# A change to a kernel

A Trainium2 kernel in raw Bass. Each change is traced through the code before it is run; then its result is given, and at the end why.

## The inputs

From the reference program:

~~~python
D_MODEL = 1024
BATCH = 1
SEQ = 128
DEPTH = 2
DEC_BATCH = 1
DEC_SEQ = 512
PAST_LEN = 128
GRID_W = 64
HEAD_DIM = 64
MLA_HEADS = 6
MLA_Q_LORA = 256
MLA_KV_LORA = 128
MLA_NOPE = 64
MLA_ROPE = 32
MLA_V = 64
NA_HEADS = 4
NA_WIN_ROWS = 8
NA_WIN_COLS = 16
GQA_HEADS = 6
GQA_KV_HEADS = 2
MIX_W = MLA_HEADS * MLA_V + NA_HEADS * HEAD_DIM + GQA_HEADS * HEAD_DIM
D_FF = -(-8 * D_MODEL // (3 * 256)) * 256
ROPE_THETA = 10000.0
Q_BLOCK = 128
EPS = 1e-6
NEG_INF = -1e30
OFF_CKV = MLA_Q_LORA
OFF_KROPE = OFF_CKV + MLA_KV_LORA
OFF_NA = OFF_KROPE + MLA_ROPE
OFF_GQA = OFF_NA + 3 * NA_HEADS * HEAD_DIM
OFF_GK = OFF_GQA + GQA_HEADS * HEAD_DIM
OFF_GV = OFF_GK + GQA_KV_HEADS * HEAD_DIM
IN_COLS = OFF_GV + GQA_KV_HEADS * HEAD_DIM
kernel_name = 'hybrid_mla_natten_gqa_diffusion_step'
~~~

The reference program's inputs, by name, type and shape:

~~~text
x_prompt: float32 [1, 128, 1024]
x_sample: float32 [1, 512, 1024]
cache_mla_ckv: float32 [1, 2, 128, 128]
cache_mla_krope: float32 [1, 2, 128, 32]
cache_na_k: float32 [1, 2, 128, 4, 64]
cache_na_v: float32 [1, 2, 128, 4, 64]
cache_gqa_k: float32 [1, 2, 128, 2, 64]
cache_gqa_v: float32 [1, 2, 128, 2, 64]
c: float32 [1, 1024]
c_ctx: float32 [1024]
w_ada: float32 [2, 1024, 6144]
b_ada: float32 [2, 6144]
norm_mix_g: float32 [2, 1024]
norm_ffn_g: float32 [2, 1024]
w_in: float32 [2, 1024, 1824]
mla_q_norm_g: float32 [2, 256]
mla_kv_norm_g: float32 [2, 128]
w_q_up: float32 [2, 256, 576]
w_kv_up: float32 [2, 128, 768]
na_rpb: float32 [2, 4, 15, 31]
gqa_q_norm_g: float32 [2, 64]
gqa_k_norm_g: float32 [2, 64]
w_out: float32 [2, 1024, 1024]
w_gate: float32 [2, 1024, 2816]
w_up: float32 [2, 1024, 2816]
w_down: float32 [2, 2816, 1024]
final_norm_g: float32 [1024]
~~~

## The kernel

This version passes the check below. Parts that the changes do not touch are left out, as marked.

~~~python
from contextlib import ExitStack
import concourse.bass as bass
from concourse import mybir
F32 = mybir.dt.float32
F32R = mybir.dt.float32r
ALU = mybir.AluOpType
ACT = mybir.ActivationFunctionType
AX = mybir.AxisListType
P = 128
DM = 1024
KD = DM // P
LAT, CTX, T = 512, 128, 640
HALF = T // 2
NT = T // P
DEPTH = 2
# ... lines 16 to 22 left out
IN_COLS = OFF_NA + 768
G_CHUNKS = 4
IC = 6
ICW = IN_COLS // IC
QW = 576
FB = 2816 // 256
NADA = 48
ADA1 = 16
RING2 = 3
SLOTS = 4
GATE = list(range(40, NADA))
REST = list(range(ADA1, GATE[0]))
REST_AT = [[0, 0, 4, 9, 14, 19, 24], [0, 0, 5, 10, 15, 20, 24]]
NEXT = list(range(ADA1)) + GATE
THREE = (3, 5, 7, 10)
AHEAD = [NEXT[2 * b - 2 + sum(t < b for t in THREE):2 * b + sum(t <= b for t in THREE)] if b else [] for b in range(FB)]
ORDER = [list(range(ADA1, NADA)), NEXT + REST]
HF_DVE = (0, 4, 7)
QB = FB - 1
A11, S3, S2, S1, A22, A12, S4 = range(7)
PRODUCTS = [(0, A11, "B11", True), (1, S2, "t2", True), (2, S3, "T3", True), (3, S1, "t1", True),
            (0, A12, "B21", False), (2, A22, "T4", False), (3, S4, "B22", False)]
# ... lines 45 to 50 stand in the diff
WIN = 713
MLA_SCALE = 96.0 ** -0.5
HD_SCALE = 0.125
HEADS = [("na", h) for h in range(4)] + [("mla", h) for h in range(6)] + [("gqa", h) for h in range(6)]
# ... lines 55 to 74 left out
    kind, h = HEADS[g]
    return (h // 3, h % 3 == 0) if kind == "gqa" else (g % 2, True)
def prep_steps(g):
    kind, h = HEADS[g]
# ... lines 79 to 86 left out
def schedule():
    def before_bank7(g):
        steps = [("BM", g)] if HEADS[g][0] == "na" else []
# ... lines 90 to 170 left out
def build(nc, a, out):
    ctx = ExitStack()
    with ctx:
        def sem(name):
            return ctx.enter_context(nc.semaphore(name))
        def sb(name, shape, dt=F32, scope=ctx):
            return scope.enter_context(nc.sbuf_tensor(name, shape, dt))
# ... lines 178 to 180 left out
        still = sb("still", [P, 512], F32R, s0)
        s0.close()
        ada_w = sb("ada_w", [P, 2, DM])
        mod = sb("mod", [P, DEPTH, NADA, 2])
# ... lines 185 to 193 left out
        b_ada = sb("b_ada", [P, DEPTH, NADA])
# ... lines 195 to 210 left out
        ident = sb("ident", [P, P])
# ... lines 212 to 227 left out
        hT = sb("hT", [P, KD, 2, T], F32R)
# ... lines 229 to 234 left out
        dlo = sb("dlo", [P, 2, DM], F32R, s13)
        dhi = sb("dhi", [P, 2, DM], F32R, s13)
# ... lines 237 to 243 left out
        draw = sb("draw", [P, 2, DM], F32, s14)
        s14.close()
        s17 = ExitStack()
        ada_g = sb("ada_g", [P, 2, DM], F32, s17)
# ... lines 248 to 252 left out
        ada_n0 = sb("ada_n0", [P, SLOTS // 2, KD, 2 * P], F32, s2)
        silu_k = sb("silu_k", [P, KD, 2], F32, s2)
        rows = sb("rows", [P, 2, 2 * P], F32, s2)
        sb("pad_z", [P, NT * IN_COLS - 6 * T - SLOTS * DM - 2 * KD - 4 * P], F32, s2)
        silu_c = sb("silu_c", [P, 2, DM], F32, s2)
# ... lines 258 to 260 left out
        sq4 = sb("sq4", [P, 4, T], F32, s9)
# ... lines 262 to 268 left out
        qm = sb("qm", [P, NT, QW])
        sb("z_end", [P, 32])
# ... lines 271 to 276 stand in the diff
        wi_raw = sb("wi_raw", [P, 2, KD, ICW], F32, s4)
        wi = sb("wi", [P, 2, 2, KD, ICW], F32R, s4)
        wq = sb("wq", [P, 2, 2, QW], F32R, s4)
        ada_wq = sb("ada_wq", [P, RING2 - 2, DM], F32, s4)
# ... lines 281 to 289 left out
        ps = ctx.enter_context(nc.psum_tensor("ps", [P, 8, 512], F32))
# ... lines 291 to 299 left out
        silu_ps = sem("silu_ps")
        ada_n_in = [sem(f"ada_n_in{i}") for i in range(SLOTS)]
# ... lines 302 to 307 stand in the diff
        wi_half_ready = sem("wi_half_ready")
        acc_first = sem("acc_first")
        ada_n_ps = sem("ada_n_ps")
        silu_done = sem("silu_done")
        ada_in = [sem(f"ada_in{i}") for i in range(5)]
        ada_done = sem("ada_done")
        coef_done = sem("coef_done")
# ... lines 315 to 320 stand in the diff
        rstd_ready = sem("rstd_ready")
        tn_ready = sem("tn_ready")
# ... lines 323 to 423 left out
        def v_sources(g, q):
# ... lines 425 to 427 left out
            for slot in range(2):
                c0 = NA_V + 64 * (h + slot) if kind == "na" else G_V + 64 * ((h + slot) // 3)
                cc = 64 * (h + slot) if kind == "na" else 64 * ((h + slot) // 3)
                cache = vc_na if kind == "na" else vc_g
# ... lines 432 to 435 left out
        def ring_of(l, t):
            if l and t not in REST:
                return 2, NEXT.index(t)
            return RING2, t - ADA1
# ... lines 440 to 448 left out
        def slot_of(l, t):
            if l == 0 and t >= GATE[0]:
                return (3, 4, 0, 1)[(t - GATE[0]) % 4]
            ring, n = ring_of(l, t)
# ... lines 453 to 458 stand in the diff
            tiles = [(m, u) for m in range(l + 1) for u in ORDER[m]][:dot_at(l, t)]
            return [(m, u) for m, u in tiles if slot_of(m, u) == slot_of(l, t)]
# ... lines 461 to 468 left out
        def window(eng, l, h):
            v = a["rpb"][l, h, :]
            src = bass.AP(tensor=v.tensor, offset=v.offset, ap=[[15, 16], [1, 8], [1, WIN]])
            eng.dma_start(win[:, 0:WIN], src).then_inc(win_in if h else win_first, 16)
        def norm_unit(po, l, u):
# ... lines 474 to 477 left out
            elif kind == "na":
# ... lines 479 to 482 left out
            po.tensor_scalar(t, t, rinv[:, u:u + 1], 1.0, ALU.mult, ALU.mult).then_inc(p_ready, 1)
        def flat(bank):
            return ps[:, bank:bank + 2, :].rearrange("p a b -> p (a b)")
        def h_of(l, nrm, k):
            if nrm:
# ... lines 488 to 499 left out
        def _(sp):
            def quarters(l, m, b, after):
                src = a["gate_q" if m == 0 else "up_q"][l, b]
# ... lines 503 to 506 left out
                sp.dma_start(wraw[:, s + A11:s + S2 + 1], src[0].unsqueeze(1).broadcast_to([P, 3, 512])).then_inc(quarter_in[m], 16)
                if after is not None:
                    sp.wait_ge(product_ps[m], after + 6)
                sp.dma_start(wraw[:, s + S1:s + A22 + 1], src[3].unsqueeze(1).broadcast_to([P, 2, 512])).then_inc(quarter_in[m], 16)
                sp.dma_start(wraw[:, s + A12], src[1]).then_inc(quarter_in[m], 16)
            def down_load(l, b):
                sp.dma_start(draw[:], a["w_down"][l, b * 256:(b + 1) * 256, :].rearrange("(j p) n -> p j n", p=P)).then_inc(down_in, 16)
            def ada_load(l, t):
# ... lines 515 to 519 left out
                sp.dma_start(dst, a["w_adaT"][l, t * P:(t + 1) * P, :]).then_inc(arrived, 16)
            def wi_load(l, c):
                if c >= 2:
                    sp.wait_ge(wi_ready, l * IC + c - 1)
                sp.dma_start(wi_raw[:, c % 2], a["w_in"][l, :, c * ICW:(c + 1) * ICW]
                             .rearrange("(k p) n -> p k n", p=P)).then_inc(wi_in[c % 2], 16)
# ... lines 526 to 534 stand in the diff
                        sp.dma_start(x[:, 4 * i:4 * i + 4, :], a["x"][4 * i * P:4 * (i + 1) * P, :]
                                     .rearrange("(k p) n -> p k n", p=P)).then_inc(x_in[i], 16)
                    first_load(0)
# ... lines 538 to 547 left out
                if l:
                    sp.wait_ge(y_ps, l * XD)
                    sp.wait_ge(silu_done, 2)
                    sp.dma_start(silu_c[:], silu_f[:]).then_inc(cond_in, 16)
# ... lines 552 to 587 left out
                if l + 1 < DEPTH:
                    sp.dma_start(silu_f[:], a["cond"].unsqueeze(0).broadcast_to([P, 2, DM])).then_inc(cond_in, 16)
# ... lines 590 to 633 left out
        def _(pe):
# ... lines 635 to 638 left out
            def token_sums(n, tile, first, last):
                bank = NORM_BANK[n]
                for t in range(NT):
                    m = pe.matmul(ps[:, bank, 2 * t:2 * t + 2], tile[:, t * P:(t + 1) * P], ones[:, 0:2],
                                  start=first and t == 0, stop=last, skip_group_check=True)
                return m
            def spread_rstd(n):
                pe.wait_ge(rstd5_ready, n + 1)
                for t in range(NT):
                    m = pe.matmul(ps[:, 6 + t // 4, (t % 4) * P:(t % 4 + 1) * P], rstd5[:, t:t + 1].broadcast_to([P, P]), ident[:],
                                  start=True, stop=True, skip_group_check=True)
                m.then_inc(rstd_ready, 1)
            def keep_warm(bank, tile, count):
                for _ in range(count):
                    pe.matmul(ps[:, bank, 0:tile.shape[-1]], tile[:, 0:P], tile, start=True, stop=True, skip_group_check=True)
            def end_norm(n):
# ... lines 655 to 665 stand in the diff
                    keep_warm(5, wi[:, 0, 0, 0, :], 18)
            def keep_busy(bank, count):
                for _ in range(count):
                    pe.matmul(ps[:, bank, :], still[:, 0:P], still[:], start=True, stop=True, skip_group_check=True)
# ... lines 670 to 673 left out
            def misc_step(l, what, g):
# ... lines 675 to 680 left out
                if (what, g) == ("Kpe", 4):
                    keep_busy(1, 3)
# ... lines 683 to 690 left out
                if what == "Qa" or (what == "Ka" and kind != "mla") or what in ("Qb", "QKb"):
                    ts_ = range(4) if what in ("Qa", "Ka") else [4]
                    for t in ts_:
                        o0 = (t % 4) * P
                        if kind == "mla":
                            m = pe.transpose(ps[0:96, 7, o0:o0 + P], qm[:, t, h * 96:(h + 1) * 96], ident[:])
                            if what == "QKb" and h < 2:
                                m = pe.transpose(ps[0:96, 7, P:2 * P], z[:, t, OFF_KR - 64:OFF_G], ident[:])
                        else:
                            qc = (NA_Q if kind == "na" else OFF_G) + 64 * h
                            kc = NA_K + 64 * h if kind == "na" else G_K + 64 * (h // 3)
# ... lines 702 to 706 left out
                            m = pe.transpose(ps[0:64, bank, o0:o0 + P], z[:, t, c0:c0 + 64], ident[:])
                            if what == "Qb" and key_slot(g)[1]:
                                m = pe.transpose(ps[0:64, bank, P:2 * P], z[:, t, kc:kc + 64], ident[:])
# ... lines 710 to 717 left out
                elif what == "Kpe":
                    for t in range(4):
                        m = pe.transpose(ps[0:96, bank, t * P:(t + 1) * P], z[:, t, OFF_KR - 64:OFF_G], ident[:])
                else:
                    tiles = [0, 1, 2, 3] if what == "Va" else [4, 5]
                    for n, t in enumerate(tiles):
                        k0 = {4: 640, 5: LAT}.get(t, t * P)
                        src = [wkv[:, q, h * P:(h + 2) * P].rearrange("p (a b) -> p a b", a=2)[:, :, 64:P] for q in range(2)]
                        m = split_mm(ps[:, 7, n * P:(n + 1) * P], ckvT[:, 0, k0:k0 + P], ckvT[:, 1, k0:k0 + P],
                                     src[0], src[1], True, True)
# ... lines 728 to 730 left out
            def latents(l, e):
                if e < 3:
                    for t in range(4):
                        m = pe.transpose(ps[:, latent_bank(e), t * P:(t + 1) * P], z[:, t, e * P:(e + 1) * P], ident[:])
                else:
                    pe.wait_ge(qm_done, l * 2 * NT + 7)
                    for n in range(3):
                        m = pe.transpose(ps[:, latent_bank(e), n * P:(n + 1) * P], z[:, 4, n * P:(n + 1) * P], ident[:])
# ... lines 739 to 750 left out
            def spread_silu():
                pe.wait_ge(silu_k_done, 1)
                pe.wait_ge(ident_in, 16)
                for q in range(2):
                    for k in range(KD):
                        m = pe.matmul(ps[:, 2 * q + k // 4, (k % 4) * P:(k % 4 + 1) * P], silu_k[:, k, q:q + 1].broadcast_to([P, P]),
# ... lines 757 to 785 stand in the diff
                    if k == KD - 1:
                        m.then_inc(z_ps, 1)
            pe.wait_ge(ones_set, 1)
# ... lines 789 to 812 stand in the diff
                    for k in range(KD):
                        first_chunk(l, k)
                for c in range(1, IC):
                    pe.wait_ge(wi_ready, l * IC + c + 1)
                    for t in range(NT):
# ... lines 818 to 820 left out
                        for k in range(KD):
                            m = split_mm(ps[:, n % 6, 0:ICW], hT[:, k, 0, t * P:(t + 1) * P], hT[:, k, 1, t * P:(t + 1) * P],
# ... lines 823 to 832 left out
                keep_busy(2, 6)
# ... lines 834 to 837 left out
                for s in SCHED:
                    if s[0] == "S":
# ... lines 840 to 842 left out
                        if g == 4 and i == 0:
                            keep_busy(1, 3)
# ... lines 845 to 852 left out
                        elif kind == "na":
# ... lines 854 to 869 left out
                        m.then_inc(s_ready, 1)
                        if u < 3:
# ... lines 872 to 879 stand in the diff
                        n = T_AT[s]
                        if mt == 0:
# ... lines 882 to 884 left out
                        a0, a1 = na_range(mt) if kind == "na" else (0, 3)
                        for i in range(a0, a1 + 1):
                            if kind == "na":
# ... lines 888 to 894 left out
                            m = pe.transpose(ps[:, 4 + n % 2, i * P:(i + 1) * P], probs[:, g % 2, i, pos:pos + P], ident[:])
# ... lines 896 to 916 left out
                    elif s[0] == "TP":
# ... lines 918 to 921 left out
                        for slot in range(2):
                            m = pe.transpose(ps[:, 4 + n % 2, slot * P:(slot + 1) * P], probs_p[:, (2 * pair + slot) % 4, :], ident[:])
# ... lines 924 to 944 left out
                def out_product(o, j, k):
                    cols = slice(j * HALF, (j + 1) * HALF)
                    return split_mm(ps[:, 2 + 2 * (o % 3) + j, 0:HALF], wo[:, o % 2, 0, k, :], wo[:, o % 2, 1, k, :],
                                    hT[:, k, 0, cols], hT[:, k, 1, cols], k == 0, k == KD - 1)
# ... lines 949 to 967 left out
                token_sums(n, rstd, True, False)
                pe.wait_ge(first_hi, 3 * l + 1)
                old = whi[:, 7]
# ... lines 971 to 977 stand in the diff
                    cols = slice(hf_ * HALF, (hf_ + 1) * HALF)
                    ll, lh = (v[:, k % 4 * P:(k % 4 + 1) * P] for v in first_slot(w, j, k // 4))
                    return split_mm(ps[:, 4 * j + 2 * w + hf_, 0:HALF], lh, ll, hT[:, k, 0, cols], hT[:, k, 1, cols],
# ... lines 981 to 996 left out
                def moving(name, q, k):
                    if name in ("B11", "B21", "B22"):
                        c0 = HALF if name[2] == "2" else 0
                        return hT[:, k + (4 if name[1] == "2" else 0), q, c0:c0 + HALF]
# ... lines 1001 to 1087 left out
        def _(sc):
            def square(n, x_first, k):
# ... lines 1090 to 1094 left out
                else:
                    if k >= 4:
                        sc.wait_ge(acc_pool, (n // 2 - 1) * (POOLED - 1) + max(1, k - 4))
                    dst = sq4[:, k % 4]
                sc.activation(dst, x[:, k], ACT.Square).then_inc(sq_ready, 1)
# ... lines 1100 to 1103 left out
                sc.activation(wi[:, c % 2, 0], wi_raw[:, c % 2], ACT.Copy).then_inc(wi_hi, 1)
            def rms(n):
                sc.wait_ge(ss_done, n + 1)
# ... lines 1107 to 1116 stand in the diff
                if l or nrm:
                    sc.wait_ge(coef_done, l * 2 + nrm)
                for k in range(KD):
                    if l == 0 and nrm == 0:
# ... lines 1121 to 1124 left out
                    own_hf = h_of(l, nrm, k)
                    out = hT[:, k, 0] if k in HF_DVE else own_hf
                    for q, (c0, c1) in enumerate(((0, LAT), (LAT, T))):
                        i = sc.activation(out[:, c0:c1], tn[:, k % 2, c0:c1], ACT.Identity,
                                          bias=mod[:, l, 24 * nrm + k, q:q + 1], scale=coef[:, nrm, k, q:q + 1])
                    if k in HF_DVE:
                        i.then_inc(h_hi, 1)
                    else:
                        own += 1
# ... lines 1134 to 1140 stand in the diff
                gb, (kb, new_keys) = g % 2, key_slot(g)
                if g >= 2:
                    sc.wait_ge(s_ready, l * UNITS + 5 * (g - 1))
                if kind == "na":
# ... lines 1145 to 1197 left out
            def exponentials(l, u):
# ... lines 1199 to 1204 left out
                if i == 4:
                    if g >= 4:
                        sc.wait_ge(pT_ps, l * TS + T_AT[("TP", g // 2 - 2)] + 1)
                    src, dst = ps[:, bk, 0:P], probs_p[:, g % 4, :]
                elif kind == "na":
                    w = (NA_M[i][1] - NA_M[i][0] + 2) * P
                    src, dst = ps[:, bk, 0:w], probs[:, g % 2, i, 0:w]
                else:
                    src = ps[:, bk:bk + 2, 0:HALF]
                    dst = probs[:, g % 2, i, :].rearrange("p (a b) -> p a b", a=2)
                sign = -1.0 if kind == "na" and i < 4 else 1.0
                sc.activation(dst, src, ACT.Exp, scale=sign, bias=negmax[:, u:u + 1], accum_out=rsum[:, u:u + 1]).then_inc(exp_done, 1)
            for l in range(DEPTH):
                if l == 0:
                    sc.wait_ge(cond_k_in, 16)
                    sc.activation(silu_k[:], silu_k[:], ACT.Silu).then_inc(silu_k_done, 1)
                    for dst, src in ((b_ada, a["b_ada"]), (norm_g, a["norm_g"]), (fin_g, a["fin_g"]), (qn_g, a["qn_g"])):
                        sc.dma_start(dst[:], src).then_inc(const_in, 16)
# ... lines 1223 to 1227 left out
                    j.then_inc(silu_done, 1)
                    def first_square(k):
# ... lines 1230 to 1232 left out
                        sc.activation(sq[:, k % 2], x[:, k], ACT.Square).then_inc(sq_ready, 1)
# ... lines 1234 to 1243 left out
                    for dst, src in ((rope, a["rope"]), (mask, a["mask"])):
                        sc.dma_start(dst[:], src).then_inc(table_in, 16)
# ... lines 1246 to 1254 left out
                for c in range(IC):
                    for t in range(NT):
                        n = c * NT + t
                        sc.wait_ge(z_ps, l * IC * NT + n + 1)
                        sc.activation(z[:, t, c * ICW:(c + 1) * ICW], ps[:, n % 6, 0:ICW], ACT.Copy).then_inc(z_done, 1)
# ... lines 1260 to 1269 left out
                    if c == 3:
                        sc.wait_ge(z_done, l * IC * NT + 2 * NT)
                        for t in range(NT):
                            sc.activation(rstd[:, 0:256], z[:, t, 0:256], ACT.Square, accum_out=stat[:, t, 0:1]).then_inc(act_own, 1)
# ... lines 1274 to 1292 left out
                for s in SCHED:
# ... lines 1294 to 1307 left out
                    elif s[0] == "OL":
                        sc.wait_ge(pv_done, l * TS + T_AT[("TP", s[1])])
                        sc.activation(hT[:, PAIR_TILE[s[1]], 0, 0:LAT], ps[:, 6, :], ACT.Copy).then_inc(o_hi, 1)
                    elif s[0] == "OP":
                        sc.wait_ge(pv_done, l * TS + T_AT[("TP", s[1])] + 1)
                        sc.activation(hT[:, PAIR_TILE[s[1]], 0, LAT:T], ps[:, 7, 0:P], ACT.Copy).then_inc(o_hi, 1)
# ... lines 1314 to 1338 left out
                for o in range(1, KD):
# ... lines 1340 to 1344 left out
                    if o == 1 and l + 1 < DEPTH:
                        sc.wait_ge(cond_in, 16)
                        sc.activation(silu_f[:], silu_f[:], ACT.Silu).then_inc(silu_done, 1)
# ... lines 1348 to 1444 left out
        def _(ve):
# ... lines 1446 to 1464 left out
            def ada_bias(l, t0, t1):
                ve.wait_ge(dots, 2 * dot_at(l, t1 - 1) + 2)
                ve.tensor_tensor(mod[:, l, t0:t1, :], mod[:, l, t0:t1, :],
                                 b_ada[:, l, t0:t1].unsqueeze(2).broadcast_to([P, t1 - t0, 2]), ALU.add).then_inc(ada_done, 1)
            def coefs(l, nrm):
                t0 = 24 * nrm + 8
                ve.wait_ge(ada_done, 2 * l + nrm)
                ve.scalar_tensor_tensor(out=coef[:, nrm], in0=mod[:, l, t0:t0 + KD, :], scalar=1.0,
                                        in1=norm_g[:, l, nrm, :].unsqueeze(2).broadcast_to([P, KD, 2]),
                                        op0=ALU.add, op1=ALU.mult).then_inc(coef_done, 1)
            def add_square(l, k):
                ve.wait_ge(sq_ready, (2 * l + 1) * KD + k + 1)
                if k == 1:
                    ve.tensor_tensor(rstd[:], sq[:, 0], sq[:, 1], ALU.add).then_inc(acc_dve, 1)
                elif k >= 2:
                    ve.wait_ge(acc_dve, l * (KD - 2) + k - 1)
                    ve.tensor_tensor(rstd[:], rstd[:], sq[:, k % 2], ALU.add).then_inc(acc_dve, 1)
# ... lines 1482 to 1489 left out
            def modulated(l, nrm):
                base = l * 2 * KD + nrm * KD
                own = (2 * l + nrm) * len(HF_DVE)
                ve.wait_ge(coef_done, 2 * l + nrm)
                ve.wait_ge(rstd_ready, 2 * l + nrm + 1)
                for k in range(KD + 1):
                    if k < KD:
                        if k >= 2:
                            ve.wait_ge(h_hi, base + k - 1)
                        ve.tensor_tensor(tn[:, k % 2], x[:, k], spread(), ALU.mult).then_inc(tn_ready, 1)
                        if k in HF_DVE:
# ... lines 1501 to 1504 left out
                            for q, (c0, c1) in enumerate(((0, LAT), (LAT, T))):
                                i = ve.tensor_scalar(h_of(l, nrm, k)[:, c0:c1], tn[:, k % 2, c0:c1], coef[:, nrm, k, q:q + 1],
                                                     mod[:, l, 24 * nrm + k, q:q + 1], ALU.mult, ALU.add)
                            i.then_inc(hf_dve, 1)
                    if k >= 1:
                        if k - 1 in HF_DVE:
# ... lines 1511 to 1520 stand in the diff
                                        op0=ALU.add, op1=ALU.mult).then_inc(coef_k, 1)
            def first_modulated():
                def low(k):
# ... lines 1524 to 1526 left out
                    lo(hT[:, k, 1], hf[:, k % 2], hT[:, k, 0]).then_inc(h_ready, 1)
                def wi_half(part, done):
                    lo(wi[:, 0, 1, part], wi_raw[:, 0, part], wi[:, 0, 0, part]).then_inc(done, 1)
                for k in range(1, KD):
                    ve.wait_ge(sq_ready, k + 1)
                    if k == 1:
                        ve.tensor_tensor(rstd[:], sq[:, 0], sq[:, 1], ALU.add).then_inc(acc_first, 1)
                    else:
# ... lines 1535 to 1542 stand in the diff
                    if k == 1:
                        low(0)
                    if k < KD:
                        if k >= 2:
                            ve.wait_ge(h_hi, k - 1)
                        ve.tensor_tensor(tn[:, k % 2], x[:, k], rstd[:], ALU.mult).then_inc(tn_ready, 1)
                        if k in HF_DVE:
# ... lines 1550 to 1552 left out
                            for q, (c0, c1) in enumerate(((0, LAT), (LAT, T))):
                                i = ve.tensor_scalar(hf[:, k % 2, c0:c1], tn[:, k % 2, c0:c1], coef[:, 0, k, q:q + 1],
                                                     mod[:, 0, k, q:q + 1], ALU.mult, ALU.add)
# ... lines 1556 to 1559 left out
                        first_mod(1)
                    if k == 1:
                        ve.wait_ge(wi_hi, 1)
# ... lines 1563 to 1568 stand in the diff
                ve.wait_ge(y_ps, y)
                for hf_, c0, c1, q in ((0, 0, HALF, 0), (1, HALF, LAT, 0), (1, LAT, T, 1)):
                    s0 = c0 - hf_ * HALF
                    i = ve.scalar_tensor_tensor(out=x[:, o, c0:c1], in0=ps[:, banks + hf_, s0:s0 + c1 - c0],
                                                scalar=mod[:, l, part * KD + o, q:q + 1], in1=x[:, o, c0:c1],
                                                op0=ALU.mult, op1=ALU.add)
                i.then_inc(x_done, 1)
            def cached_keys(l, g):
                kind, h = HEADS[g]
                gb, (kb, new_keys) = g % 2, key_slot(g)
                if kind == "na":
                    n, src, r = g, kc_na[0:64, h, :], slice(0, 64)
                elif kind == "gqa" and new_keys:
                    n, src, r = 6 + kb, kc_g[0:64, h // 3, :], slice(0, 64)
                elif kind == "mla" and h < 2:
                    n, src, r = g, kc_pe[64:96, :], slice(64, 96)
# ... lines 1585 to 1587 left out
                if kind == "na" and h == 0:
# ... lines 1589 to 1591 left out
                lo(K[r, kb, 1, LAT:640], src, K[r, kb, 0, LAT:640])
            def misc_lo_part(l, what, g):
# ... lines 1594 to 1597 left out
                if what in ("Qa", "Qb", "QKb"):
# ... lines 1599 to 1603 left out
                    i = ve.scalar_tensor_tensor(out=dst, in0=ps[r, bank, 0:c1 - c0], scalar=scale,
                                                in1=f(Q[r, gb, 0, c0:c1]), op0=ALU.mult, op1=ALU.subtract)
# ... lines 1606 to 1616 left out
                else:
                    pair = g // 2
                    t0, n = (0, 4) if what == "Va" else (4, 2)
                    src = ps[:, 7, 0:n * P].rearrange("p (t a b) -> p t a b", t=n, a=2)
# ... lines 1621 to 1639 left out
            for l in range(DEPTH):
                if l:
                    inverse(2 * l)
                def g_sum(t, squares):
                    ve.wait_ge(gsq, l * NT + t + 1)
                    ve.tensor_reduce(stat[:, t, 2:10], squares.rearrange("p (h d) -> p h d", h=8), AX.X, ALU.add).then_inc(gstat, 1)
                def g_mean():
                    ve.wait_ge(gstat, l * NT + NT)
                    ve.tensor_scalar(stat[:, :, 2:10], stat[:, :, 2:10], 1.0 / 64, EPS, ALU.mult, ALU.add).then_inc(cstat_ms, 1)
                def g_divide(t):
# ... lines 1650 to 1654 left out
                    ve.tensor_tensor(zg, zg, stat[:, t, 2:10].unsqueeze(2).broadcast_to([P, 8, 64]), ALU.mult).then_inc(dve_own, 1)
                def g_gain(t):
                    ve.wait_ge(dve_own, l * NT + t + 1)
                    ve.tensor_tensor(z[:, t, OFF_G:G_V], z[:, t, OFF_G:G_V], g8[:], ALU.mult).then_inc(g_norm, 1)
                if l == 0:
                    first_modulated()
                    ve.wait_ge(silu_done, 1)
                else:
                    modulated(l, 0)
                for c in range(1, IC):
                    wi_split(l, c)
                    if c == IC - 1:
                        ve.wait_ge(act_own, (l + 1) * 2 * NT)
                        ve.tensor_scalar(stat[:, :, 0:1], stat[:, :, 0:1], 1.0 / 256, EPS, ALU.mult, ALU.add)
                        ve.tensor_scalar(stat[:, :, 1:2], stat[:, :, 1:2], 1.0 / P, EPS, ALU.mult, ALU.add).then_inc(cstat_ms, 1)
# ... lines 1670 to 1683 left out
                for t in range(NT):
                    ve.tensor_scalar(z[:, t, 0:256], z[:, t, 0:256], stat[:, t, 0:1], None, ALU.mult)
                    ve.scalar_tensor_tensor(out=z[:, t, OFF_CKV:OFF_KR], in0=z[:, t, OFF_CKV:OFF_KR],
                                            scalar=stat[:, t, 1:2], in1=kv_g[:], op0=ALU.mult, op1=ALU.mult).then_inc(c_norm, 1)
# ... lines 1688 to 1693 left out
                for s in SCHED:
                    if s[0] == "S":
# ... lines 1696 to 1700 left out
                        if kind == "na" and i < 4:
                            w = (NA_M[i][1] - NA_M[i][0] + 2) * P
                            ve.wait_ge(bias_ready, l * 16 + 4 * g + i + 1)
                            ve.tensor_tensor_reduce(out=ps[:, bk, 0:w], in0=ps[:, bk, 0:w],
                                                    in1=bias_h[:, g % 2, UNIT_OFF[i]:UNIT_OFF[i] + w], scale=-1.0, scalar=HUGE,
                                                    op0=ALU.add, op1=ALU.min, accum_out=negmax[:, u:u + 1]).then_inc(max_ready, 1)
                        else:
                            src = ps[:, bk, 0:P] if i == 4 else ps[:, bk:bk + 2, 0:HALF]
# ... lines 1709 to 1723 left out
                    elif s[0] in ("OL", "OP"):
# ... lines 1725 to 1727 left out
                        lo(hT[:, o, 1, c0:c1], ps[:, bank, 0:c1 - c0], hT[:, o, 0, c0:c1]).then_inc(o_ready, 1)
# ... lines 1729 to 1750 left out
                for o in range(1, KD):
                    wo_split(o)
                    if o == 1 and l == 0:
                        ve.wait_ge(silu_done, 2)
# ... lines 1755 to 1828 left out
                def other_operands():
# ... lines 1830 to 1838 left out
                    ve.scalar_tensor_tensor(out=B21, in0=B12, scalar=-1.0, in1=B21, op0=ALU.mult,
# ... lines 1840 to 1845 left out
                def seven_first():
                    base, n0 = l * 4, l * QB
                    def first_product(j, hf_):
                        ve.wait_ge(sl_ready, base + 2 * j + hf_ + 1)
                        ve.wait_ge(gu_ps, base * 2 + 4 * j + 2 + hf_ + 1)
                        ve.tensor_tensor(first_piece(hf_), first_piece(hf_), ps[:, 4 * j + 2 + hf_, 0:HALF], ALU.mult).then_inc(mm_ready, 1)
# ... lines 1852 to 1868 left out
                def down_phase(b):
# ... lines 1870 to 1877 left out
                        if o == 3 and b < FB - 1:
                            quarter_lo(0, n, 2)
# ... lines 1880 to 1885 stand in the diff
                def seven_block(b):
                    n = l * QB + b - 1
# ... lines 1888 to 1923 left out
                if l + 1 < DEPTH:
                    ada_bias(l + 1, 0, ADA1)
# ... lines 1926 to 1929 left out
            for k in range(KD):
                ve.scalar_tensor_tensor(out=x[:, k], in0=x[:, k], scalar=fin_g[:, k:k + 1], in1=spread(),
                                        op0=ALU.mult, op1=ALU.mult).then_inc(y_ready, 1)
        @block.gpsimd
        def _(po):
            def rotate_step(j, own, n, d, view, cos, sin, tmp):
# ... lines 1936 to 1939 left out
                if j < 2:
                    return po.tensor_tensor(t4[:, :, :, j, :], halves[:, :, :, 1 - j, :],
                                            s4[:, :, j, :].unsqueeze(1).broadcast_to([P, n, 2, w]), ALU.mult).then_inc(pool_own, 1)
                if j == 2:
                    po.wait_ge(pool_own, own + 2)
                    return po.tensor_tensor(view, view, cos.unsqueeze(1).broadcast_to([P, n, d]), ALU.mult).then_inc(pool_own, 1)
# ... lines 1946 to 1954 left out
            def add_squares(l):
                for k in range(1, POOLED):
                    po.wait_ge(sq_ready, (2 * l + 2) * KD + k + 1)
                    if k == 1:
                        po.tensor_tensor(rstd[:], sq4[:, 0], sq4[:, 1], ALU.add).then_inc(acc_pool, 1)
                    else:
                        po.wait_ge(acc_pool, l * (POOLED - 1) + k - 1)
                        po.tensor_tensor(rstd[:], rstd[:], sq4[:, k % 4], ALU.add).then_inc(acc_pool, 1)
            po.wait_ge(table_in, 32)
            for l in range(DEPTH):
# ... lines 1965 to 1972 left out
                for t in range(4):
                    if t:
                        po.wait_ge(q_roped, l * 8 + t)
                    rotate(l * OWN + 3 * t, 1, 32, z[:, t, OFF_KR:OFF_G].unsqueeze(1), rope[:, t, 0, 64:96], rope[:, t, 1, 64:96],
                           rstd[:, LAT:LAT + 32].unsqueeze(1)).then_inc(q_roped, 1)
# ... lines 1978 to 1988 left out
                for s in SCHED:
                    if s[0] == "BM":
# ... lines 1991 to 1997 left out
                        for n in range(4):
# ... lines 1999 to 2002 left out
                            src = bass.AP(tensor=w.tensor, offset=w.offset + WIN - 1 - 15 * kc0,
                                          ap=[list(w.ap[0]), [-15, cols], [-1, ROWS]])
                            c0, b0 = NA_OFF[n], BIAS_OFF[n]
                            po.tensor_tensor(bias_h[:, h % 2, b0:b0 + cols * ROWS].rearrange("p (c r) -> p c r", r=ROWS), src,
                                             mask[:, c0 // ROWS:c0 // ROWS + cols].unsqueeze(2).broadcast_to([P, cols, ROWS]),
                                             ALU.add).then_inc(bias_ready, 1)
# ... lines 2009 to 2034 left out
                def sums(m, b):
                    n = l * QB + b - 1
                    src = a["gate_q" if m == 0 else "up_q"][l, b]
                    po.wait_ge(quarter_in[m], 48 * n + 48)
                    po.dma_start(wraw[:, 7 * m + S3:7 * m + S1 + 1], src[2].unsqueeze(1).broadcast_to([P, 3, 512]),
                                 accum_op=ALU.add).then_inc(sum_in[m], 16)
                    po.wait_ge(sum_in[m], 32 * n + 16)
                    po.dma_start(wraw[:, 7 * m + S2], src[3], accum_op=ALU.add).then_inc(sum_in[m], 16)
# ... lines 2043 to 2047 left out
                    po.tensor_tensor(wraw[:, 7 * m + S4], wraw[:, 7 * m + S2], wraw[:, 7 * m + A12], ALU.add).then_inc(s4_done[m], 1)
# ... lines 2049 to 2074 left out
    return rope, mask, np.eye(P, dtype=np.float32)
def kernel(**inputs):
# ... lines 2077 to 2080 left out
    rope, mask, ident = constants()
# ... lines 2082 to 2126 left out
~~~

## The check

Each version is built for the chip and then run in the instruction-level simulator with its race detector on. The run must end, and the outputs must be finite and agree with the reference within bounds. A version can fail by a data race, a semaphore race, a deadlock, NaN or inf, wrong values, a read of memory that it has not written, or a refusal by the build. The simulator fills memory that was never written with NaN and refuses most reads of bytes that still belong to an earlier tile.

## Change 1, to the kernel above

~~~diff
--- before.py
+++ after.py
@@ -45,6 +45,8 @@
 SPLITS = [slice(A11, A22 + 1, 4), slice(S3, S1 + 1, 2), slice(S2, S2 + 1), slice(A12, S4 + 1)]
 PIECES = [(1, 1), (0, 0), (1, 0), (0, 1)]
 NORM_BANK = [4, 3, 1, 3, 1]
+BY_DVE = (2, 5)
+BY_PE = [k for k in range(KD) if k not in BY_DVE]
 FIRST_BANK = [3, 3, 7, 7, 7, 7, 7, 7]
 POOLED = 5
 KEYS = 768
@@ -271,6 +273,8 @@
         s18 = ExitStack()
         sb("pad_n", [P, 2 * QW + 4 * KD * ICW], F32, s18)
         ada_n1 = sb("ada_n1", [P, SLOTS // 2, KD, 2 * P], F32, s18)
+        sb("pad_j", [P, 2 * KD * ICW - 2 * SLOTS // 2 * DM], F32, s18)
+        junk_n = sb("junk_n", [P, DM], F32, s18)
         s18.close()
         s4 = ExitStack()
         wq_raw = sb("wq_raw", [P, 2, QW], F32, s4)
@@ -302,6 +306,7 @@
         rows_ps = sem("rows_ps")
         rows_done = sem("rows_done")
         mod_done = sem("mod_done")
+        first_dots = sem("first_dots")
         coef_k = sem("coef_k")
         rstd_copied = sem("rstd_copied")
         wi_half_hi = sem("wi_half_hi")
@@ -315,6 +320,7 @@
         sq_ready = sem("sq_ready")
         acc_dve = sem("acc_dve")
         acc_pool = sem("acc_pool")
+        sq_pair = sem("sq_pair")
         ss_done = sem("ss_done")
         rms_ready = sem("rms_ready")
         rstd5_ready = sem("rstd5_ready")
@@ -453,6 +459,8 @@
             return n % ring
         def first_w(k):
             return ada_n0[:, k % 2] if k % SLOTS < 2 else ada_n1[:, k % 2]
+        def first_tiles(k):
+            return first_w(k).rearrange("p a b -> p (a b)").rearrange("p (w n) -> p w n", w=2)
         def dot_at(l, t):
             return l * len(ORDER[0]) + ORDER[l].index(t)
         def slot_users(l, t):
@@ -526,9 +534,15 @@
             for l in range(DEPTH):
                 if l == 0:
                     def first_load(k):
-                        if k >= SLOTS:
-                            sp.wait_ge(rows_ps, k - SLOTS + 1)
-                        sp.dma_start(first_w(k), a["w_ada_first"][k]).then_inc(ada_n_in[k % SLOTS], 16)
+                        if k - SLOTS in BY_DVE:
+                            sp.wait_ge(first_dots, 4 * BY_DVE.index(k - SLOTS) + 4)
+                        elif k >= SLOTS:
+                            sp.wait_ge(rows_ps, BY_PE.index(k - SLOTS) + 1)
+                        if k in BY_DVE:
+                            src = a["w_adaT"][0, 0:ADA1 * P, :].rearrange("(w k p) n -> k p w n", w=2, p=P)[k]
+                            sp.dma_start(first_tiles(k), src).then_inc(ada_n_in[k % SLOTS], 16)
+                        else:
+                            sp.dma_start(first_w(k), a["w_ada_first"][k]).then_inc(ada_n_in[k % SLOTS], 16)
                     sp.dma_start(silu_k[:], a["condT"]).then_inc(cond_k_in, 16)
                     sp.dma_start(ident[:], a["ident"]).then_inc(ident_in, 16)
                     for i in range(2):
@@ -655,11 +669,11 @@
                 pe.wait_ge(acc_pool, n // 2 * (POOLED - 1))
                 pe.wait_ge(x_done, n // 2 * XD - 2)
                 token_sums(n, rstd, True, False)
-                for k in range(POOLED, KD):
-                    pe.wait_ge(sq_ready, n * KD + k + 1)
-                    m = token_sums(n, sq4[:, k % 4], False, k == KD - 1)
-                m.then_inc(ss_done, 1)
-                keep_warm(0, hT[:, 4, 0, 0:512], 4)
+                pe.wait_ge(sq_pair, n // 2)
+                token_sums(n, sq4[:, (KD - 2) % 4], False, False)
+                pe.wait_ge(sq_ready, n * KD + KD)
+                token_sums(n, sq4[:, (KD - 1) % 4], False, True).then_inc(ss_done, 1)
+                keep_warm(0, hT[:, 4, 0, 0:512], 1)
                 spread_rstd(n)
                 if n < 2 * DEPTH:
                     pe.wait_ge(wi_ready, n // 2 * IC + 1)
@@ -757,29 +771,31 @@
                                       ident[:], start=True, stop=True, skip_group_check=True)
                     m.then_inc(silu_ps, 1)
             def first_rows(k):
+                n = BY_PE.index(k)
                 pe.wait_ge(ada_n_in[k % SLOTS], 16 * (k // SLOTS + 1))
-                if k:
-                    pe.wait_ge(rows_done, k)
+                if n:
+                    pe.wait_ge(rows_done, n)
                 for j in range(KD):
                     m = pe.matmul(ps[0:2, 5, 0:2 * P], silu_k[:, j], first_w(k)[:, j, :], start=j == 0, stop=j == KD - 1,
                                   skip_group_check=True)
                 m.then_inc(rows_ps, 1)
             def first_columns(k):
-                pe.wait_ge(rows_done, k + 1)
-                if k == 0:
+                n = BY_PE.index(k)
+                pe.wait_ge(rows_done, n + 1)
+                if n == 0:
                     pe.wait_ge(silu_done, 1)
                 else:
-                    pe.wait_ge(mod_done, k)
-                if k == 2:
+                    pe.wait_ge(mod_done, BY_PE[n - 1] + 1)
+                if k == BY_PE[2]:
                     pe.wait_ge(rstd_copied, 1)
                 for half in range(2):
-                    m = pe.matmul(ps[:, FIRST_BANK[k], 2 * half:2 * half + 2], rows[0:2, k % 2, half * P:(half + 1) * P], ident[0:2, 0:2],
+                    m = pe.matmul(ps[:, FIRST_BANK[k], 2 * half:2 * half + 2], rows[0:2, n % 2, half * P:(half + 1) * P], ident[0:2, 0:2],
                                   start=True, stop=True, skip_group_check=True)
                 m.then_inc(ada_n_ps, 1)
             def first_chunk(l, k):
                 pe.wait_ge(h_ready, l * 2 * KD + k + 1)
                 for t in range(NT):
-                    if t == 2 and l == 0 and k + 2 < KD:
+                    if t == 2 and l == 0 and k + 2 in BY_PE:
                         first_columns(k + 2)
                     m = split_mm(ps[:, t, 0:ICW], hT[:, k, 0, t * P:(t + 1) * P], hT[:, k, 1, t * P:(t + 1) * P],
                                  wi[:, 0, 0, k, :], wi[:, 0, 1, k, :], k == 0, k == KD - 1)
@@ -789,24 +805,22 @@
             for l in range(DEPTH):
                 if l == 0:
                     spread_silu()
-                    keep_warm(4, ident[:], 24)
+                    keep_warm(4, ident[:], 12)
                     first_rows(0)
                     pe.wait_ge(acc_first, KD - 1)
                     token_sums(0, rstd, True, True).then_inc(ss_done, 1)
                     first_columns(0)
-                    keep_warm(2, ident[:], 6)
+                    keep_warm(2, ident[:], 3)
                     spread_rstd(0)
                     first_rows(1)
-                    keep_warm(2, ident[:], 3)
                     first_columns(1)
-                    first_rows(2)
                     pe.wait_ge(wi_half_ready, 1)
                     pe.wait_ge(mod_done, 2)
                     for k in range(KD):
                         if k == KD // 2:
                             pe.wait_ge(wi_ready, 1)
                         first_chunk(l, k)
-                        if k + 3 < KD:
+                        if k + 3 in BY_PE:
                             first_rows(k + 3)
                 else:
                     pe.wait_ge(wi_ready, l * IC + 1)
@@ -872,8 +886,6 @@
                             keep_busy(4, 3)
                         if u == 10:
                             pe.wait_ge(qm_done, l * 2 * NT + 2 * NT)
-                        if kind == "na" and u >= 10:
-                            keep_busy(1, 2)
                     elif s[0] == "T":
                         _, g, mt = s
                         kind = HEADS[g][0]
@@ -971,7 +983,7 @@
                 keep_warm(2, old, 4)
                 pe.wait_ge(sq_ready, n * KD + KD)
                 token_sums(n, sq[:, (KD - 1) % 2], False, True).then_inc(ss_done, 1)
-                keep_warm(2, old, 4)
+                keep_warm(2, old, 1)
                 spread_rstd(n)
                 keep_warm(2, old, 10)
                 def gate_up(j, w, hf_, k):
@@ -1107,10 +1119,11 @@
                 sums = ps[:, NORM_BANK[n], 0:2 * NT].rearrange("p (t a) -> p t a", a=2)[:, :, 0]
                 sc.activation(rms5[:], sums, ACT.Sqrt, scale=1.0 / DM, bias=eps[:]).then_inc(rms_ready, 1)
             def rows_out(k):
-                sc.wait_ge(rows_ps, k + 1)
-                if k >= 2:
-                    sc.wait_ge(ada_n_ps, k - 1)
-                sc.activation(rows[0:2, k % 2], ps[0:2, 5, 0:2 * P], ACT.Copy).then_inc(rows_done, 1)
+                n = BY_PE.index(k)
+                sc.wait_ge(rows_ps, n + 1)
+                if n >= 2:
+                    sc.wait_ge(ada_n_ps, n - 1)
+                sc.activation(rows[0:2, n % 2], ps[0:2, 5, 0:2 * P], ACT.Copy).then_inc(rows_done, 1)
             def modulated(l, nrm):
                 base = l * 2 * KD + nrm * KD
                 own = (2 * l + nrm) * (KD - len(HF_DVE))
@@ -1134,7 +1147,7 @@
                         i.then_inc(hf_act, 1)
                         sc.wait_ge(hf_act, own)
                         sc.activation(hT[:, k, 0], own_hf, ACT.Copy).then_inc(h_hi, 1)
-                    if l == 0 and nrm == 0 and k + 2 < KD:
+                    if l == 0 and nrm == 0 and k + 2 in BY_PE:
                         rows_out(k + 2)
             def cached_keys(l, g):
                 kind, h = HEADS[g]
@@ -1511,10 +1524,23 @@
                             ve.wait_ge(hf_dve, own - (1 if k in HF_DVE else 0))
                         ve.wait_ge(h_hi, base + k)
                         lo(hT[:, k - 1, 1], h_of(l, nrm, k - 1), hT[:, k - 1, 0]).then_inc(h_ready, 1)
+            def first_dot(k, half):
+                n = 4 * BY_DVE.index(k) + 2 * half
+                ve.wait_ge(ada_n_in[k % SLOTS], 16 * (k // SLOTS + 1))
+                for q in range(2):
+                    if n + q:
+                        ve.wait_ge(first_dots, n + q)
+                    ve.scalar_tensor_tensor(out=junk_n[:], in0=first_tiles(k)[:, half], scalar=1.0, in1=silu_c[:, q], op0=ALU.mult,
+                                            op1=ALU.mult, accum_out=mod[:, 0, k + KD * half, q:q + 1]).then_inc(first_dots, 1)
             def first_mod(k):
-                ve.wait_ge(ada_n_ps, k + 1)
-                ve.tensor_tensor(mod[:, 0, k:ADA1:KD, :], ps[:, FIRST_BANK[k], 0:4].rearrange("p (t q) -> p t q", q=2),
-                                 b_ada[:, 0, k:ADA1:KD].unsqueeze(2).broadcast_to([P, 2, 2]), ALU.add).then_inc(mod_done, 1)
+                both = mod[:, 0, k:ADA1:KD, :]
+                if k in BY_DVE:
+                    ve.wait_ge(first_dots, 4 * BY_DVE.index(k) + 4)
+                    src = both
+                else:
+                    ve.wait_ge(ada_n_ps, BY_PE.index(k) + 1)
+                    src = ps[:, FIRST_BANK[k], 0:4].rearrange("p (t q) -> p t q", q=2)
+                ve.tensor_tensor(both, src, b_ada[:, 0, k:ADA1:KD].unsqueeze(2).broadcast_to([P, 2, 2]), ALU.add).then_inc(mod_done, 1)
                 ve.wait_ge(mod_done, k + 1)
                 ve.scalar_tensor_tensor(out=coef[:, 0, k], in0=mod[:, 0, KD + k, :], scalar=1.0,
                                         in1=norm_g[:, 0, 0, k:k + 1].broadcast_to([P, 2]),
@@ -1535,8 +1561,10 @@
                         ve.wait_ge(acc_first, k - 1)
                         ve.tensor_tensor(rstd[:], rstd[:], sq[:, k % 2], ALU.add).then_inc(acc_first, 1)
                 ve.wait_ge(const_in, 16 * 4)
+                ve.wait_ge(silu_done, 1)
                 first_mod(0)
                 inverse(0)
+                first_dot(BY_DVE[0], 0)
                 for k in range(KD + 1):
                     if k == 0:
                         ve.wait_ge(rstd_copied, 1)
@@ -1563,6 +1591,10 @@
                         wi_half(slice(KD // 2, KD), wi_ready)
                     if k >= 2:
                         low(k - 1)
+                    if k and k + 2 in BY_DVE:
+                        first_dot(k + 2, 0)
+                    if k + 1 in BY_DVE:
+                        first_dot(k + 1, 1)
                     if 1 <= k < KD - 1:
                         first_mod(k + 1)
             def residual(l, y, o, banks, part):
@@ -1880,6 +1912,8 @@
                     if b == FB - 1:
                         seven_residual(b, 6)
                         seven_residual(b, 7)
+                        ve.wait_ge(sq_ready, (2 * l + 2) * KD + KD - 1)
+                        ve.tensor_tensor(sq4[:, (KD - 2) % 4], sq4[:, POOLED % 4], sq4[:, (KD - 2) % 4], ALU.add).then_inc(sq_pair, 1)
                 def ahead(b, i):
                     if l + 1 < DEPTH:
                         ada(l + 1, AHEAD[b][i])
~~~

### Trace

1. Hunks in order.
- Constants `BY_DVE=(2,5)`, `BY_PE=[0,1,3,4,6,7]`.
- `pad_j` and `junk_n` in scope s18.
- Semaphores `first_dots`, `sq_pair`.
- `first_tiles`: a [P,2,1024] view of an `ada_n` tile.
- `first_load`: new release waits, and a `w_adaT` source for k=2,5.
- `end_norm`: squares 5 and 6 arrive summed in `sq4[:,2]`; fewer `keep_warm` matmuls.
- PE `first_rows`/`first_columns`/`first_chunk`: counts become positions in BY_PE; `first_rows(2)` and some warm matmuls go.
- `keep_busy(1, 2)` and three `keep_warm(2, old)` matmuls go.
- ACT `rows_out`: BY_PE positions.
- DVE `first_dot`, a branch in `first_mod`, an early `silu_done` wait, two dot calls in the loop.
- DVE adds `sq4[:,1]` into `sq4[:,2]` after the last residuals.

2. Placement of `junk_n`. With 1824 input columns, ICW=304 and KD*ICW=2432 floats. Scopes s18 and s4 start at the same place. s4: `wq_raw` 0–1152, `wi_raw` to 6016, `wi` to 15744, `wq` to 18048, `ada_wq` to 19072. s18: `pad_n` 10880, `ada_n1` 10880–14976 (wi slot 1), `pad_j` = 4864−4096 = 768 up to 15744, `junk_n` 15744–16768. So `junk_n` lies wholly in `wq`, and s18 stays shorter than s4. The question is whether `wq` is written while dots still run. The lines that write `wq` are left out. A write after ACT's modulated loop is ordered: `first_mod(5)` waits `first_dots` 8 before `mod_done` and `coef_k`, and ACT must see `coef_k` for k=5. A DVE write of `wq` after `first_modulated` has also passed that wait.

3. Dot arithmetic. `"(w k p) n -> k p w n"` over 2048 rows with w=2, p=128 gives k=8, and `[k]` is [128,2,1024], the shape of `first_tiles(k)`. Row (w*8+k)*128+p is tile t=k+8w, and the dot goes to `mod[:, 0, k + KD * half, q:q + 1]`. The PE path writes columns `2 * half` + q, read as `mod[:,0,k:16:8,:]`: the same layout. The in-place add of `b_ada` has identical input and output patterns. Does `w_adaT` hold rows 0–2047? `ada_load` indexes `[l, t * P...]` and layer 1 uses t=0..15, so the shape covers them.

4. `silu_c` before the first dot. ACT's `j.then_inc(silu_done,1)` stands ahead of its squares, so DVE's new wait before `first_mod(0)` does not depend on later DVE work. `silu_c` must stay valid past `first_modulated`, since the old code waits `silu_done` 1 right after it. That closes it.

5. Dot semaphores. `first_dot(2,0)`: n=0, no wait, then ≥1. At loop k=1, `first_dot(2,1)`: ≥2, ≥3. At k=3, `first_dot(5,0)`: ≥4, ≥5. At k=4, `first_dot(5,1)`: ≥6, ≥7. Every rewrite of `junk_n` waits for the preceding instruction. `first_mod(2)` at k=1 waits 4, `first_mod(5)` at k=4 waits 8; both follow their dots. Same-engine reads of `mod` are therefore semaphored, which matters because the Trainium skill's VectorE page says DRAIN alone does not make a read-after-write safe.

6. Tile reuse. Load 4 waits `rows_ps` 1, load 5 waits 2, load 6 waits `first_dots` 4, load 7 waits `rows_ps` 3 (k=3 is position 2). Each is the last reader of the tile. Slot counts: tile 5 is `ada_n_in[1]`≥32, tile 6 `ada_n_in[2]`≥32. Later z writes over `ada_n0` need z_ps, hence h_ready 8, which follows DVE's `first_dots` 8 wait.

7. Is there a cycle?
- Before the loop, PE runs rows 0, columns 0 (rows_done 1, silu_done), rows 1, columns 1 (rows_done 2, mod_done 1).
- PE k=0: chunk 0 has no columns; then rows 3 (rows_done 2). ACT k=1 publishes h_hi, then `rows_out(3)` needs rows_ps 3, ada_n_ps 1.
- PE k=1: columns 3 need rows_done 3, mod_done 2, rstd_copied. DVE k=2 does low(1) before `first_mod(3)`, which waits ada_n_ps 3.
- PE then does rows 4; ACT k=2 `rows_out(4)`. PE k=2: columns 4 need mod_done 4, given by `first_mod(3)`; DVE k=3 waits ada_n_ps 4 only after low(2).
- PE k=3: rows 6. k=4: columns 6 need rows_done 5, mod_done 5; DVE k=5 waits ada_n_ps 5 after low(4). Then rows 7.
- PE k=5: columns 7 need rows_done 6, mod_done 7; DVE k=6 waits 6.

The chain advances. One further wait is SP's `first_dots` 4 before load 6: DVE reaches it at k=1, after `wi_hi` 1, so w_in chunk 0 must be queued earlier. The old load 7 waited `rows_ps` 4, which followed chunk 0, so it was queued before load 7; whether also before load 6 is in left-out lines 538–547.

8. PSUM. Bank 3 gets columns 0 and 1 with mod_done 1 between, and chunks start after mod_done 2. Bank 7's first columns are now k=3, and the `rstd_copied` wait moved to `BY_PE[2]`=3. Columns 4, 6 and 7 wait mod_done 4, 5, 7; the last bank-7 reads are `first_mod` 3, 4, 6, giving exactly 4, 5, 7. Bank 5 is rewritten after rows_done n. `rows[n%2]` reuse: n=2 waits ada_n_ps 1, n=5 waits 4. No two engines share a bank unordered, which the skill's PSUM page calls a hardware error.

9. Pair sum. Squares 5, 6, 7 are in sq4[1], [2], [3]. DVE waits `(2l+2)*8+7`, so square 6 is complete, and square 5 before it. ACT overwrites sq4[1] and [2] only after `acc_pool` 1 and 2, so Pool has finished with squares 1 and 2. PE waits `sq_pair` n//2 = 1, 2 for n=2, 4. It sums rstd (five squares), sq4[2] (5+6), sq4[3] (7): all eight, stop only at the end. Could DVE stall for ever? Square 6 needs x[6], whose `seven_residual(b, 6)` precedes the wait, and Pool's additions, which depend on squares 0–4. Nothing later on DVE is shown as needed. The next writers of sq4 follow PE's ss_done, itself after `sq_pair`.

10. The removed `keep_warm` and `keep_busy` matmuls carry no `then_inc` and no wait. `ss_done` moves onto the last real token sum. In `first_rows(2)` the removed rows_ps count is matched by the renumbered waits.

11. Correction to step 7's doubt: the natural emission queues chunk 0 of w_in with the early loads, yet no printed line proves it. The riskiest new access is the dot output over `wq`; the line ordering it is `ve.wait_ge(first_dots, 4 * BY_DVE.index(k) + 4)` in `first_mod`, for writers after modulation. No printed line gives a fault; a pass is forecast, with hidden SP order and early `wq` writes the remaining risks.

Verdict before the run: it passes the check (chance of passing: 85 in 100).

### Result

The version passed the check.

## Why change 1 passed

A near version deadlocked:

~~~text
DeadlockException: Deadlock detected!
simulate(): machine quiescent with 33 timeline(s) still parked — deadlock:
  core 0 I-10382: parked on SemWait { wait: SyncWait { sync_type: semaphore, id: 124, ant_name: Some("ada_n_ps"), wait_mode: sem_ge_imm, wait_value: Some(3), wait_reg: None }, receive_overhead_ns: 7 }
  core 0 I-14655: parked on SemWait { wait: SyncWait { sync_type: semaphore, id: 151, ant_name: Some("z_done"), wait_mode: sem_ge_imm, wait_value: Some(10), wait_reg: None }, receive_overhead_ns: 35 }
[cut]
~~~

From that version to this one:

~~~diff
--- before.py
+++ after.py
@@ -46,5 +46,5 @@
 PIECES = [(1, 1), (0, 0), (1, 0), (0, 1)]
 NORM_BANK = [4, 3, 1, 3, 1]
-BY_DVE = (3, 6)
+BY_DVE = (2, 5)
 BY_PE = [k for k in range(KD) if k not in BY_DVE]
 FIRST_BANK = [3, 3, 7, 7, 7, 7, 7, 7]
@@ -787,5 +787,5 @@
                 else:
                     pe.wait_ge(mod_done, BY_PE[n - 1] + 1)
-                if k == 2:
+                if k == BY_PE[2]:
                     pe.wait_ge(rstd_copied, 1)
                 for half in range(2):
@@ -796,6 +796,6 @@
                 pe.wait_ge(h_ready, l * 2 * KD + k + 1)
                 for t in range(NT):
-                    if t == 2 and l == 0 and k + 1 in BY_PE[2:]:
-                        first_columns(k + 1)
+                    if t == 2 and l == 0 and k + 2 in BY_PE:
+                        first_columns(k + 2)
                     m = split_mm(ps[:, t, 0:ICW], hT[:, k, 0, t * P:(t + 1) * P], hT[:, k, 1, t * P:(t + 1) * P],
                                  wi[:, 0, 0, k, :], wi[:, 0, 1, k, :], k == 0, k == KD - 1)
@@ -821,6 +821,6 @@
                             pe.wait_ge(wi_ready, 1)
                         first_chunk(l, k)
-                        if k + 2 in BY_PE:
-                            first_rows(k + 2)
+                        if k + 3 in BY_PE:
+                            first_rows(k + 3)
                 else:
                     pe.wait_ge(wi_ready, l * IC + 1)
@@ -1565,4 +1565,5 @@
                 first_mod(0)
                 inverse(0)
+                first_dot(BY_DVE[0], 0)
                 for k in range(KD + 1):
                     if k == 0:
@@ -1591,5 +1592,5 @@
                     if k >= 2:
                         low(k - 1)
-                    if k + 2 in BY_DVE:
+                    if k and k + 2 in BY_DVE:
                         first_dot(k + 2, 0)
                     if k + 1 in BY_DVE:
~~~

The easiest place to break was the loop between PE's columns and DVE's `first_mod`. DVE does `low(k - 1)` in trip k and only then `first_mod(k + 1)`; PE enters `first_chunk(l, k)` after `h_ready` k+1, which `low(k)` supplies.

In the near version, `first_columns(k + 1)` sat inside chunk k. With `BY_DVE = (3, 6)`, column 2 is the third PE column, so `first_mod(2)` in DVE trip 1 waits for `ada_n_ps` 3. That increment lies inside chunk 1, behind `h_ready` 2, which `low(1)` gives in DVE trip 2, after the blocked wait. The message's `ada_n_ps` at 3 fits this cycle exactly. The `z_done` wait at 10 is likely downstream.

The passing version issues `first_columns(k + 2)` in chunk k. Column 3 is in chunk 1, and DVE trip 2 does `low(1)` before `first_mod(3)` asks for `ada_n_ps` 3. Residue 2 is DVE's own, so `first_mod(2)` needs only `first_dots` 4. `first_rows(k + 3)` puts rows 3 after chunk 0, ahead of column 3. The deciding rule, from the code and message: an in-order queue must not wait on an increment that needs its own later instruction.

On a chip. No chip run of this version is shown, and a pass in the simulator leaves that open.

The trace in hindsight. Step 7 decided it: it set `low(1)` before `first_mod(3)` and followed columns 3, 4, 6 and 7, whose counts recount correctly. One false statement: step 10's "`ss_done` moves onto the last real token sum"; the old `m` already was the last `token_sums`, so it stayed there. Step 11 named the `wq` overlay as riskiest, though the near failure was the cycle step 7 closed.

Steps 2 and 4 rested on left-out lines for `wq` writers and `silu_c`; the place of the first `w_in` load was a guess in step 11. The pass settles that, in the simulator, these caused no race or deadlock.

To carry over. When per-index work is interleaved between two in-order engines, check for each index that the producer's chunk can start on something the consumer issues before its wait; shifting the index by one can close a cycle.
